# Residual-load semaphores, the query-weight load slice and the zeroing of the attention weight tails in the hybrid attention/conv/FFN block

A Trainium2 kernel in raw Bass, reviewed for correctness before it was run.

## The reference

~~~python
import math
import jax, jax.numpy as jnp
from jax import lax
import numpy as np
D_MODEL = 1024
BATCH = 1
SEQ = 1024
DEPTH = 1
CHUNK = 64
N_META = 16
N_SB_HEADS = 8
SB_HEAD_DIM = 64
SB_WIDTH = N_SB_HEADS * SB_HEAD_DIM
CONV_CHANNELS = 512
CONV_KERNEL = 31
MIX_WIDTH = SB_WIDTH + CONV_CHANNELS
IN_COLS = 3 * SB_WIDTH + 2 * CONV_CHANNELS
D_FF = ((8 * D_MODEL // 3 + 255) // 256) * 256
QUERY_BLOCK = 128
EPS = 1e-6
kernel_name = "hybrid_stickbreak_conformer_conv_block"
def _rmsnorm(x, g):
    xf = x.astype(jnp.float32)
    y = xf * lax.rsqrt(jnp.mean(xf * xf, axis=-1, keepdims=True) + EPS)
    return (y * g.astype(jnp.float32)).astype(x.dtype)
def _layernorm(x, g, b):
    xf = x.astype(jnp.float32)
    mu = jnp.mean(xf, axis=-1, keepdims=True)
    var = jnp.mean(jnp.square(xf - mu), axis=-1, keepdims=True)
    y = (xf - mu) * lax.rsqrt(var + EPS)
    return (y * g.astype(jnp.float32) + b.astype(jnp.float32)).astype(x.dtype)
def _stick_breaking_attention(q, k, v):
    b, l, h, dh = q.shape
    n_blocks = -(-l // QUERY_BLOCK)
    lp = n_blocks * QUERY_BLOCK
    pad = [(0, 0), (0, lp - l), (0, 0), (0, 0)]
    q = jnp.pad(q, pad)
    k = jnp.pad(k, pad)
    v = jnp.pad(v, pad)
    scale = 1.0 / math.sqrt(dh)
    q_blocks = q.reshape(b, n_blocks, QUERY_BLOCK, h, dh).transpose(1, 0, 2, 3, 4)
    starts = jnp.arange(n_blocks, dtype=jnp.int32) * QUERY_BLOCK
    key_pos = jnp.arange(lp, dtype=jnp.int32)
    def one_block(args):
        qi, start = args
        z = jnp.einsum('bqhd,bkhd->bhqk', qi, k).astype(jnp.float32) * scale
        t = start + jnp.arange(QUERY_BLOCK, dtype=jnp.int32)
        mask = key_pos[None, :] < t[:, None]
        log_beta = jax.nn.log_sigmoid(z)
        log_1m_beta = jnp.where(mask, jax.nn.log_sigmoid(-z), 0.0)
        rev = lax.cumsum(log_1m_beta, axis=3, reverse=True)
        excl = jnp.concatenate([rev[..., 1:], jnp.zeros_like(rev[..., :1])], axis=-1)
        w = jnp.where(mask, jnp.exp(log_beta + excl), 0.0)
        return jnp.einsum('bhqk,bkhd->bqhd', w.astype(v.dtype), v)
    out = lax.map(one_block, (q_blocks, starts))
    out = out.transpose(1, 0, 2, 3, 4).reshape(b, lp, h, dh)
    return out[:, :l]
def _conformer_conv(a, gate, dw_w, dw_b, ln_g, ln_b):
    u = a * jax.nn.sigmoid(gate)
    c = u.shape[-1]
    u = lax.conv_general_dilated(
        u, dw_w.astype(u.dtype)[:, None, :], window_strides=(1,),
        padding=[(CONV_KERNEL - 1, 0)],
        dimension_numbers=('NWC', 'WIO', 'NWC'), feature_group_count=c)
    u = u + dw_b.astype(u.dtype)
    u = _layernorm(u, ln_g, ln_b)
    return jax.nn.silu(u)
def setup_inputs(seed: int = 0) -> dict:
    key = jax.random.key(seed)
    ks = jax.random.split(key, 16)
    f32 = jnp.float32
    nrm = lambda k, shape, s: jax.random.normal(k, shape, f32) * s
    return {
        "x": jax.random.normal(ks[0], (BATCH, SEQ, D_MODEL), f32),
        "meta_tokens": nrm(ks[1], (N_META, D_MODEL), 1.0),
        "mix_norm_g": 1.0 + nrm(ks[2], (DEPTH, D_MODEL), 0.02),
        "w_in": nrm(ks[3], (DEPTH, D_MODEL, IN_COLS), D_MODEL ** -0.5),
        "conv_dw_w": nrm(ks[4], (DEPTH, CONV_KERNEL, CONV_CHANNELS), CONV_KERNEL ** -0.5),
        "conv_dw_b": nrm(ks[5], (DEPTH, CONV_CHANNELS), 0.02),
        "conv_ln_g": 1.0 + nrm(ks[6], (DEPTH, CONV_CHANNELS), 0.02),
        "conv_ln_b": nrm(ks[7], (DEPTH, CONV_CHANNELS), 0.02),
        "w_out": nrm(ks[8], (DEPTH, MIX_WIDTH, D_MODEL), MIX_WIDTH ** -0.5),
        "ffn_norm_g": 1.0 + nrm(ks[9], (DEPTH, D_MODEL), 0.02),
        "w_gate": nrm(ks[10], (DEPTH, D_MODEL, D_FF), D_MODEL ** -0.5),
        "w_up": nrm(ks[11], (DEPTH, D_MODEL, D_FF), D_MODEL ** -0.5),
        "w_down": nrm(ks[12], (DEPTH, D_FF, D_MODEL), D_FF ** -0.5),
        "final_norm_g": 1.0 + nrm(ks[13], (D_MODEL,), 0.02),
    }
def reference(x, meta_tokens, mix_norm_g, w_in, conv_dw_w, conv_dw_b, conv_ln_g, conv_ln_b,
              w_out, ffn_norm_g, w_gate, w_up, w_down, final_norm_g):
    b = x.shape[0]
    meta = jnp.broadcast_to(meta_tokens.astype(x.dtype)[None], (b, N_META, D_MODEL))
    h = jnp.concatenate([meta, x], axis=1)
    l = h.shape[1]
    for i in range(DEPTH):
        hn = _rmsnorm(h, mix_norm_g[i])
        proj = jnp.einsum('bld,dc->blc', hn, w_in[i])
        q, k, v, ca, cg = jnp.split(
            proj, [SB_WIDTH, 2 * SB_WIDTH, 3 * SB_WIDTH, 3 * SB_WIDTH + CONV_CHANNELS], axis=-1)
        heads = lambda t: t.reshape(b, l, N_SB_HEADS, SB_HEAD_DIM)
        attn = _stick_breaking_attention(heads(q), heads(k), heads(v)).reshape(b, l, SB_WIDTH)
        conv = _conformer_conv(ca, cg, conv_dw_w[i], conv_dw_b[i], conv_ln_g[i], conv_ln_b[i])
        mixed = jnp.concatenate([attn, conv], axis=-1)
        h = h + jnp.einsum('blc,cd->bld', mixed, w_out[i])
        hn = _rmsnorm(h, ffn_norm_g[i])
        g = jnp.einsum('bld,df->blf', hn, w_gate[i])
        u = jnp.einsum('bld,df->blf', hn, w_up[i])
        h = h + jnp.einsum('blf,fd->bld', jax.nn.silu(g) * u, w_down[i])
    h = _rmsnorm(h, final_norm_g)
    return h[:, N_META:]
_drawn_inputs = setup_inputs
def setup_inputs(seed=0):
    import zlib
    import numpy as np
    out = dict(_drawn_inputs(seed))
    spreads = {}
    factors = {'mix_norm_g': 4.137,
     'conv_dw_b': 3.813,
     'conv_ln_g': 15.863,
     'conv_ln_b': 36.056,
     'ffn_norm_g': 4.37,
     'final_norm_g': 20.543}
    for name, (base, spread) in spreads.items():
        noise = np.random.default_rng([zlib.crc32(name.encode()), seed]).standard_normal(out[name].shape)
        drawn = base * np.exp(spread * noise) if base else spread * noise
        out[name] = __import__('jax').numpy.asarray(drawn.astype(out[name].dtype))
    for name, factor in factors.items():
        out[name] = (out[name] * factor).astype(out[name].dtype)
    return out
~~~

## The kernel before

This version failed with a semaphore race:

~~~text
SemaphoreRace: SP (I-182) increments semaphore 154:xres_loaded from 16 to 32 and is not ordered after DVE (I-2112)'s wait for it >= 16, which can be met by SP (I-180) (incremented it to 16) and also by this update: on hardware the wait may pass after either.
~~~

Parts that the change does not touch are left out, as marked.

~~~python
import math
from contextlib import ExitStack
import concourse.bass as bass
from concourse import mybir
F32 = mybir.dt.float32
F32R = mybir.dt.float32r
BF16 = mybir.dt.bfloat16
ALU = mybir.AluOpType
ACT = mybir.ActivationFunctionType
P = 128
BANK = 512
PASSES = ((0, 0), (0, 1), (1, 0))
def hybrid_block(nc, x, meta_tokens, mix_norm_g, w_in, conv_dw_w, conv_dw_b, conv_ln_g, conv_ln_b,
                 w_out, ffn_norm_g, w_gate, w_up, w_down, final_norm_g, out, v_dram):
    D = x.shape[2]
    L = x.shape[1]
    META = meta_tokens.shape[0]
    T = META + L
    KD = D // P
    TILES = L // P
    CONV_K, CH = conv_dw_w.shape[1], conv_dw_w.shape[2]
    FF = w_gate.shape[2]
    CHUNKS = FF // P // 2
    SB = w_out.shape[1] - CH
    DH = 64
    PAIRS = SB // (2 * DH)
    KB = T // P + 1
    PAD = CONV_K - 1 - META
    SCALE = 1.0 / math.sqrt(DH)
    EPS = 1e-6
    assert PAIRS == CH // P == 4 and TILES == 8 and KD == 8
    w_in_t = w_in[0].rearrange("(k p) c -> p k c", p=P)
    w_out_t = w_out[0].rearrange("(k p) c -> p k c", p=P)
    w_gate_t = w_gate[0].rearrange("(k p) c -> p k c", p=P)
    w_up_t = w_up[0].rearrange("(k p) c -> p k c", p=P)
    w_down_t = w_down[0].rearrange("(f p) c -> p f c", p=P)
    Q0, K0, V0, CA0, CG0 = 0, SB, 2 * SB, 3 * SB, 3 * SB + CH
    W3 = 2 * (-(-T // 6))
    ALL_TOKENS = [(g * W3, min(W3, T - g * W3)) for g in range(3)]
    OUT_TOKENS = [(META + g * BANK, BANK) for g in range(L // BANK)]
    UNITS = [(h, i) for h in range(2) for i in range(TILES)]
    def width(i):
        return META + P * (i + 1)
    def z_chunks(i):
        w = width(i)
        n = -(-w // BANK)
        c = max(2 * (-(-w // (2 * n))), 256)
# ... lines 48 to 56 left out
    CZ, CT = counted(z_chunks), counted(t_banks)
    NZ, NT, NU, NG = CZ[-1], CT[-1], len(UNITS), len(UNITS) // 4
    assert NZ % 2 == 0 and NT % 4 == 0
    GROUPS = ([("k", g) for g in range(3)] + [("q", g) for g in range(2)]
              + [("cg", g) for g in range(3)] + [("ca", g) for g in range(3)])
    FIRST = 5
    DVE_G = {("k", g): g for g in range(3)} | {("q", g): 3 + g for g in range(2)} | {("ca", g): 5 + g for g in range(3)}
    NP = CONV_K + 3
    ctx = ExitStack()
    with ctx:
        def sem(name):
            return ctx.enter_context(nc.semaphore(name))
        def region(name, size, *stages):
            found = []
            for tensors in stages:
                with ExitStack() as stack:
                    for n, shape, dt in tensors:
                        found.append(stack.enter_context(nc.sbuf_tensor(n, shape, dt)))
            ctx.enter_context(nc.sbuf_tensor(name, [P, size], F32))
            return found
        (hn_hi, hn_lo, wo_hi, wo_lo, gu1_hi, gu1_lo, wd_hi, wd_lo, wd_raw, act_hi, act_lo, sil, prod) = region(
# ... lines 78 to 80 left out
            [("gu1_hi", [P, 2, KD, P], F32R), ("gu1_lo", [P, 2, KD, P], F32R),
             ("wd_hi", [P, 2, D], F32R), ("wd_lo", [P, 2, D], F32R), ("wd_raw", [P, 2, D], F32),
             ("act_hi", [P, 2, L], F32R), ("act_lo", [P, 2, L], F32R),
             ("sil", [P, L], F32), ("prod", [P, L], F32)])
        (xin, xnorm, g1b, v_stage, qst, kd, wbeta, gq, w_t, vs, hn2_hi, hn2_lo) = region(
            "region2", 2 * KD * L,
            [("xin", [P, 2, D], F32), ("xnorm", [P, 2, D], F32), ("g1b", [P, D], F32),
             ("v_stage", [P, 2, SB], F32)],
            [("qst", [P, 2, L], F32R), ("kd", [P, 2, 2, T], F32R), ("wbeta", [P, 3, KB * P], F32),
             ("gq", [P, 3, T], F32), ("w_t", [P, 4, 4, P], F32), ("vs", [P, KB, P], F32)],
            [("hn2_hi", [P, KD, L], F32R), ("hn2_lo", [P, KD, L], F32R)])
        (wv_hi, wv_lo, mix) = region(
            "region3", KD * L,
            [("wv_hi", [P, KD, SB], F32R), ("wv_lo", [P, KD, SB], F32R)],
            [("mix", [P, TILES, KD, P], F32)])
        (wp_hi, wp_lo, ms_hi, ms_lo, xn2, g2b, ost, gfb) = region(
            "region4", 4 * KD * P,
            [("wp_hi", [P, 2, KD, P], F32R), ("wp_lo", [P, 2, KD, P], F32R)],
            [("ms_hi", [P, 2, 4, P], F32R), ("ms_lo", [P, 2, 4, P], F32R), ("xn2", [P, D], F32),
             ("g2b", [P, D], F32)],
            [("ost", [P, 2, D], F32), ("gfb", [P, D], F32)])
        (par_nat, u_pad, u_next, acc, gu0_hi, gu0_lo) = region(
            "region5", PAD + 2 * T + 2 * L,
            [("par_nat", [NP, CH], F32)],
            [("u_pad", [P, PAD + T], F32), ("u_next", [P, T], F32), ("acc", [P, 2, L], F32)],
            [("gu0_hi", [P, 2, KD, P], F32R), ("gu0_lo", [P, 2, KD, P], F32R)])
        def keep(name, shape, dt):
            return ctx.enter_context(nc.sbuf_tensor(name, shape, dt))
        raw = keep("raw", [P, 2, KD * P], F32)
        ones = keep("ones", [P, 1], F32)
        ident = keep("ident", [P, P], F32)
        ident_bf = keep("ident_bf", [P, P], BF16)
        mask_bf = keep("mask_bf", [P, P], BF16)
        par = keep("par", [P, 4, NP], F32)
        parp = keep("parp", [P, NP], F32)
        half = keep("half", [P, 1], F32)
        sumsq = keep("sumsq", [P, 3 * (TILES + 1)], F32)
        var = keep("var", [P, 3 * (TILES + 1)], F32)
        rstd = keep("rstd", [P, 3 * (TILES + 1)], F32)
        bn6 = keep("bn6", [P, 6], F32)
        bn2 = keep("bn2", [P, 2 * TILES], F32)
        ln_var = keep("ln_var", [P, TILES], F32)
        ln_rstd = keep("ln_rstd", [P, TILES], F32)
        ps = ctx.enter_context(nc.psum_tensor("ps", [P, 8, BANK], F32))
        PJ, Z, TB, PV = 0, 2, 4, 6
        gu_hi, gu_lo = [gu0_hi, gu1_hi], [gu0_lo, gu1_lo]
        par_loaded, g1_loaded, g2_loaded, gf_loaded = sem("par_loaded"), sem("g1_loaded"), sem("g2_loaded"), sem("gf_loaded")
        x_loaded = [sem("x_loaded0"), sem("x_loaded1")]
        consts, par_t, par_ready = sem("consts"), sem("par_t"), sem("par_ready")
        x_sumsq, x_var, x_rstd, xn_ready = sem("x_sumsq"), sem("x_var"), sem("x_rstd"), sem("xn_ready")
        xt_ready, xhi_ready, xlo_ready = sem("xt_ready"), sem("xhi_ready"), sem("xlo_ready")
        raw_loaded = [sem("raw_loaded0"), sem("raw_loaded1")]
        whi_done, wlo_done = sem("whi_done"), sem("wlo_done")
        v_ready, v_copied = sem("v_ready"), sem("v_copied")
        v_stored = [sem("v_stored0"), sem("v_stored1")]
        pj_ready, pj_free_dve, pj_free_act = sem("pj_ready"), sem("pj_free_dve"), sem("pj_free_act")
        pj_hi = sem("pj_hi")
        k_dup, v_loaded, v_zeroed = sem("k_dup"), sem("v_loaded"), sem("v_zeroed")
        u_zeroed, u_ready, conv_step = sem("u_zeroed"), sem("u_ready"), sem("conv_step")
        z_ready, z_free, scanned, w_ready = sem("z_ready"), sem("z_free"), sem("scanned"), sem("w_ready")
        tail_zeroed, t_ready, t_copied, pv_used, pv_evac = sem("tail_zeroed"), sem("t_ready"), sem("t_copied"), sem("pv_used"), sem("pv_evac")
        ln_t, ln_stat, ln_agg, ln_var_s, ln_rstd_s, ln_norm = sem("ln_t"), sem("ln_stat"), sem("ln_agg"), sem("ln_var_s"), sem("ln_rstd_s"), sem("ln_norm")
        ln_back, ln_silu, ms_hi_s, ms_lo_s, ms_used = sem("ln_back"), sem("ln_silu"), sem("ms_hi_s"), sem("ms_lo_s"), sem("ms_used")
        xres_loaded, wo_ready, h_ready = sem("xres_loaded"), sem("wo_ready"), sem("h_ready")
        h_sumsq, h_var, h_rstd, hn_ready = sem("h_sumsq"), sem("h_var"), sem("h_rstd"), sem("hn_ready")
        ht_ready, hhi_ready, hlo_ready = sem("ht_ready"), sem("hhi_ready"), sem("hlo_ready")
        wd_loaded, dhi_done, dlo_done = sem("wd_loaded"), sem("dhi_done"), sem("dlo_done")
        g_ready, u_ready2, silu_done, prod_done = sem("g_ready"), sem("u_ready2"), sem("silu_done"), sem("prod_done")
        act_hi_s, act_lo_s, d_ready, d_added = sem("act_hi_s"), sem("act_lo_s"), sem("d_ready"), sem("d_added")
        o_sumsq, o_var, o_rstd, o_ready = sem("o_sumsq"), sem("o_var"), sem("o_rstd"), sem("o_ready")
        o_stored = [sem("o_stored0"), sem("o_stored1")]
        block = ctx.enter_context(nc.Block())
        CH_V, CH_CG0, CH_CA0, CH_K0, CH_Q0 = 0, 4, 5, 6, 7
        CH_LOOP = 8
        CH_WO = CH_LOOP + 4 * (PAIRS - 1)
        CH_GU = CH_WO + KD
        def pj_bank(kind, g):
            return PJ + GROUPS.index((kind, g)) % 2
        def pj_count(kind, g, p):
            return 6 + 11 * p + GROUPS.index((kind, g)) + 1
        def used_up(kind, p):
            return pj_ready, pj_count(kind, 1 if kind == "q" else 2, p)
        def freed(kind, g, p):
            if kind == "cg":
                return pj_free_act, 3 + 3 * p + g + 1
            return pj_free_dve, 3 + 8 * p + DVE_G[kind, g] + 1
        def tok(kind, g):
            return OUT_TOKENS[g] if kind == "q" else ALL_TOKENS[g]
        def chunk_loaded(j):
            return raw_loaded[j % 2], 16 * (j // 2 + 1)
        @block.sync
        def _(sp):
# ... lines 173 to 186 left out
            def tile_of(slot):
                return raw[:, slot, :].rearrange("p (k c) -> p k c", k=KD)
            def load_tile(j, slot, src_t, col):
                load_chunk(j, tile_of(slot), src_t[:, :, bass.ds(col, P)], slot)
            load_x(0)
            load_x(1)
            for j in range(4):
                if j < 2:
                    sp.dma_start(raw[:, j, :].rearrange("p (k c) -> p k c", k=2),
                                 w_in_t[:, 2 * j:2 * j + 2, V0:V0 + SB]).then_inc(raw_loaded[j], 16)
                else:
                    load_chunk(j, raw[:, j % 2, :].rearrange("p (k c) -> p k c", k=2),
                               w_in_t[:, 2 * j:2 * j + 2, V0:V0 + SB], j % 2)
                load_x(2 + j)
            for t in range(6, TILES + 1):
                load_x(t)
            load_tile(CH_CG0, 0, w_in_t, CG0)
            load_tile(CH_CA0, 1, w_in_t, CA0)
            load_tile(CH_K0, 0, w_in_t, K0)
            load_tile(CH_Q0, 1, w_in_t, Q0)
            sp.wait_ge(v_stored[0], 16 * 5)
            sp.wait_ge(v_stored[1], 16 * 4)
            sp.wait_ge(v_zeroed, 1)
            def pair_loads(p, more):
                if more:
                    load_tile(CH_LOOP + 4 * p, 0, w_in_t, CG0 + P * (p + 1))
                    load_tile(CH_LOOP + 4 * p + 1, 1, w_in_t, CA0 + P * (p + 1))
                else:
                    for k in range(2):
                        load_chunk(CH_WO + k, raw[:, k, :], w_out_t[:, k, :], k)
                sp.wait_ge(pv_used, NT * p)
                FB = T // P
                sp.dma_start(vs[:, 0:FB, :], v_dram[0:FB * P, bass.ds(P * p, P)].rearrange(
                    "(b p) c -> p b c", p=P)).then_inc(v_loaded, 16)
                sp.dma_start(vs[0:T - FB * P, FB, :], v_dram[FB * P:T, bass.ds(P * p, P)]).then_inc(v_loaded, 16)
                sp.wait_ge(pj_free_dve, 3 + 8 * p + 3)
                sp.dma_start(kd[DH:2 * DH, :, :, :].bitcast(F32), kd[0:DH, :, :, :].bitcast(F32)).then_inc(k_dup, 16)
                if more:
                    load_tile(CH_LOOP + 4 * p + 2, 0, w_in_t, K0 + P * (p + 1))
                    load_tile(CH_LOOP + 4 * p + 3, 1, w_in_t, Q0 + P * (p + 1))
            with sp.Fori(0, PAIRS - 1) as p:
                pair_loads(p, True)
            pair_loads(PAIRS - 1, False)
            for k in range(2, KD):
                load_chunk(CH_WO + k, raw[:, k % 2, :], w_out_t[:, k, :], k % 2)
            sp.wait_ge(*used_up("q", PAIRS - 1))
            sp.dma_start(g2b[:, :], ffn_norm_g[0].partition_broadcast(P)).then_inc(g2_loaded, 16)
            load_tile(CH_GU, 0, w_gate_t, 0)
            load_tile(CH_GU + 1, 1, w_up_t, 0)
            for i in range(TILES):
                sp.wait_ge(ms_lo_s, 2 * i + 2)
                sp.dma_start(mix[:, i, :, :].rearrange("p k t -> p (k t)"),
                             x[0, i * P:(i + 1) * P, :]).then_inc(xres_loaded, 16)
            sp.wait_ge(wo_ready, 2 * TILES)
            sp.wait_ge(ht_ready, TILES)
            sp.dma_start(gfb[:, :], final_norm_g.partition_broadcast(P)).then_inc(gf_loaded, 16)
            def ffn_loads(c, more):
                f = 2 * c
                load_tile(CH_GU + 2 * f + 2, 0, w_gate_t, P * (f + 1))
                load_tile(CH_GU + 2 * f + 3, 1, w_up_t, P * (f + 1))
                sp.wait_ge(dlo_done, c)
                sp.dma_start(wd_raw[:, :, :], w_down_t[:, bass.ds(f, 2), :]).then_inc(wd_loaded, 16)
                if more:
                    load_tile(CH_GU + 2 * f + 4, 0, w_gate_t, P * (f + 2))
                    load_tile(CH_GU + 2 * f + 5, 1, w_up_t, P * (f + 2))
            with sp.Fori(0, CHUNKS - 1) as c:
                ffn_loads(c, True)
            ffn_loads(CHUNKS - 1, False)
            for i in range(TILES):
                sp.wait_ge(o_ready, i + 1)
                sp.dma_start(out[0, i * P:(i + 1) * P, :], ost[:, i % 2, :]).then_inc(o_stored[i % 2], 16)
            for s in o_stored:
                sp.wait_ge(s, 16 * TILES // 2)
        @block.gpsimd
        def _(pool):
            pool.memset(ident[:, :], 0.0).then_inc(consts, 1)
            pool.memset(ident_bf[:, :], 0.0).then_inc(consts, 1)
            pool.memset(mask_bf[:, :], -1e30).then_inc(consts, 1)
            pool.memset(half[:, :], -0.5).then_inc(consts, 1)
            pool.memset(ones[:, :], 1.0).then_inc(consts, 1)
            pool.wait_ge(consts, 5)
            pool.affine_select(out=ident[:, :], in_=ident[:, :], compare_op=ALU.not_equal, fill=1.0,
                               base=0, pattern=[[-1, P]], channel_multiplier=1).then_inc(consts, 1)
            pool.affine_select(out=ident_bf[:, :], in_=ident_bf[:, :], compare_op=ALU.not_equal, fill=1.0,
                               base=0, pattern=[[-1, P]], channel_multiplier=1).then_inc(consts, 1)
            pool.affine_select(out=mask_bf[:, :], in_=mask_bf[:, :], compare_op=ALU.is_ge, fill=0.0,
                               base=0, pattern=[[1, P]], channel_multiplier=-1).then_inc(consts, 1)
            def root(src, v, dst, scale, ready, n, v_sem, r_sem):
                pool.wait_ge(ready, n)
                pool.tensor_scalar(v, src, scale, EPS, ALU.mult, ALU.add).then_inc(v_sem, 1)
                pool.wait_ge(v_sem, n)
                rows = src.shape[0]
                pool.tensor_tensor(dst, v, half[0:rows, :], ALU.pow).then_inc(r_sem, 1)
            def x_root(t):
                r = META if t == 0 else P
                root(sumsq[0:r, t:t + 1], var[0:r, t:t + 1], rstd[0:r, t:t + 1], 1.0 / D, x_sumsq, t + 1, x_var, x_rstd)
            def lo(j, slot, dst, hi):
                pool.wait_ge(whi_done, j + 1)
                pool.tensor_tensor(dst, raw[:, slot, :], hi.bitcast(F32), ALU.subtract).then_inc(wlo_done, 1)
            def wp(t, slot):
                return t[:, slot, :, :].rearrange("p k c -> p (k c)")
            def wv(t, j):
                return t[:, 2 * j:2 * j + 2, :].rearrange("p k c -> p (k c)")
            x_root(0)
            x_root(1)
            for t in range(2, TILES + 1):
                if t < 6:
                    lo(t - 2, t % 2, wv(wv_lo, t - 2), wv(wv_hi, t - 2))
                x_root(t)
            for j in (CH_CG0, CH_CA0, CH_K0, CH_Q0):
                lo(j, j % 2, wp(wp_lo, j % 2), wp(wp_hi, j % 2))
            pool.wait_ge(par_ready, 1)
            pool.memset(u_pad[:, 0:PAD], 0.0).then_inc(u_zeroed, 1)
            pool.wait_ge(xlo_ready, TILES + 1)
            pool.wait_ge(v_stored[0], 16 * 5)
            pool.wait_ge(v_stored[1], 16 * 4)
            pool.memset(vs[:, KB - 1, :], 0.0).then_inc(v_zeroed, 1)
            def pair(p, more):
                if more:
                    for n in range(2):
                        lo(CH_LOOP + 4 * p + n, n, wp(wp_lo, n), wp(wp_hi, n))
                for n, (h, i) in enumerate(UNITS):
                    if i < 3:
                        pool.wait_ge(t_ready, NT * p + (CT[n - 2] if n >= 3 else 0))
                        pool.memset(wbeta[:, n % 3, width(i):KB * P], 0.0).then_inc(tail_zeroed, 1)
                    if i == 2 and h == 0 and more:
                        for m in (2, 3):
                            lo(CH_LOOP + 4 * p + m, m % 2, wp(wp_lo, m % 2), wp(wp_hi, m % 2))
            with pool.Fori(0, PAIRS - 1) as p:
                pair(p, True)
            pair(PAIRS - 1, False)
            for k in range(KD):
                lo(CH_WO + k, k % 2, wo_lo[:, k, :], wo_hi[:, k, :])
            for n in range(2):
                lo(CH_GU + n, n, wp(gu0_lo, n), wp(gu0_hi, n))
            for i in range(TILES):
                pool.wait_ge(ln_agg, i + 1)
                pool.tensor_scalar(ln_var[:, i:i + 1], bn2[:, 2 * i + 1:2 * i + 2], 1.0, EPS, ALU.mult, ALU.add).then_inc(ln_var_s, 1)
                pool.wait_ge(ln_var_s, i + 1)
                pool.tensor_tensor(ln_rstd[:, i:i + 1], ln_var[:, i:i + 1], half[:, :], ALU.pow).then_inc(ln_rstd_s, 1)
                if i >= 1:
                    h_root = TILES + i
                    root(sumsq[:, h_root:h_root + 1], var[:, h_root:h_root + 1], rstd[:, h_root:h_root + 1],
                         1.0 / D, h_sumsq, i, h_var, h_rstd)
            n = 2 * TILES
            root(sumsq[:, n:n + 1], var[:, n:n + 1], rstd[:, n:n + 1], 1.0 / D, h_sumsq, TILES, h_var, h_rstd)
            def ffn(c, more):
                f = 2 * c
                for n in range(2):
                    lo(CH_GU + 2 * f + 2 + n, n, wp(gu1_lo, n), wp(gu1_hi, n))
# ... lines 337 to 348 left out
        def _(act):
# ... lines 350 to 417 left out
            def pair(p, more):
# ... lines 419 to 425 left out
                if more:
                    hi(CH_LOOP + 4 * p, 0, wp(0), used_up("k", p))
                for g in range(2):
                    split_hi("q", g, p)
                if more:
                    hi(CH_LOOP + 4 * p + 1, 1, wp(1), used_up("q", p))
                    act.wait_ge(u_ready, 2 * p + 2)
                    sigmoid_gate(p)
                    hi(CH_LOOP + 4 * p + 2, 0, wp(0), used_up("cg", p))
                def sigmoids(n):
                    h, i = UNITS[n]
                    act.wait_ge(t_ready, NT * p + (CT[n - 2] if n >= 3 else 0))
                    chunks = z_chunks(i)
                    for c, (c0, _, used) in enumerate(chunks):
# ... lines 440 to 442 left out
                        act.activation(gq[:, n % 3, c0:c0 + used], zp, ACT.Sigmoid, scale=-SCALE)
                        act.activation(wbeta[:, n % 3, c0:c0 + used], zp, ACT.Sigmoid, scale=SCALE).then_inc(z_free, 1)
                def copy_t(n):
                    for b, blocks in enumerate(t_banks(UNITS[n][1])):
# ... lines 447 to 460 left out
                if more:
                    hi(CH_LOOP + 4 * p + 3, 1, wp(1), used_up("ca", p))
                for n in range(NU):
                    if n + 2 < NU:
# ... lines 465 to 484 left out
            def mix_hi(i, part):
                if i and part == 0:
                    act.wait_ge(ms_used, i)
                if i and part == 1:
                    act.wait_ge(wo_ready, 2 * i)
                if part:
                    act.wait_ge(ln_silu, 4 * (i + 1))
                act.activation(ms_hi[:, part, :, :], mix[:, i, 4 * part:4 * part + 4, :], ACT.Copy).then_inc(ms_hi_s, 1)
            def square_h(i):
                act.wait_ge(h_ready, 2 * (i + 1))
                if i:
                    act.wait_ge(ht_ready, i)
# ... lines 497 to 515 left out
            evac_h(TILES - 1)
            act.wait_ge(wo_ready, 2 * TILES)
            def ffn_hi(j, n, dst, wait):
                hi(j, n, dst[:, n, :, :].rearrange("p k c -> p (k c)"), wait)
# ... lines 520 to 530 left out
                for n in range(2):
                    ffn_hi(CH_GU + 2 * f + 2 + n, n, gu1_hi, None if first else (u_ready2, 2 * f))
                silu(f)
                if more:
                    for n in range(2):
                        ffn_hi(CH_GU + 2 * f + 4 + n, n, gu0_hi, (u_ready2, 2 * f + 2))
                act_split(f, 0, 16 * c)
                act.wait_ge(wd_loaded, 16 * (c + 1))
                act.activation(wd_hi[:, :, :], wd_raw[:, :, :], ACT.Copy).then_inc(dhi_done, 1)
                silu(f + 1)
                act_split(f + 1, 1, 16 * c)
            ffn(0, True, True)
            with act.Fori(1, CHUNKS - 1) as c:
                ffn(c, False, True)
            ffn(CHUNKS - 1, False, False)
            for i in range(TILES):
                act.wait_ge(d_added, 16 * (CHUNKS - 1) + 2 * (i + 1))
                if i == 0:
                    act.wait_ge(hlo_ready, TILES)
                if i >= 2:
                    act.wait_ge(o_stored[i % 2], 16 * (i // 2))
                act.activation(ost[:, i % 2, :], mix[:, i, :, :].rearrange("p k t -> p (k t)"), ACT.Square,
                               accum_out=sumsq[:, 2 * TILES + 1 + i:2 * TILES + 2 + i]).then_inc(o_sumsq, 1)
        @block.vector
        def _(dve):
            dve.wait_ge(consts, 5)
            dve.wait_ge(par_t, 1)
            dve.tensor_copy(par[:, :, :], ps[:, PJ, 0:4 * NP].rearrange("p (c n) -> p c n", c=4)).then_inc(par_ready, 1)
            def norm_x(t):
                r = META if t == 0 else P
                if t == 0:
                    dve.wait_ge(g1_loaded, 16)
                dve.wait_ge(x_rstd, t + 1)
                dve.scalar_tensor_tensor(out=xnorm[0:r, t % 2, :], in0=xin[0:r, t % 2, :], scalar=rstd[0:r, t:t + 1],
                                         in1=g1b[0:r, :], op0=ALU.mult, op1=ALU.mult).then_inc(xn_ready, 1)
            def lo_x(t):
                n, c0 = (META, 0) if t == 0 else (P, META + (t - 1) * P)
                b = (TB, Z)[t % 2]
                dve.wait_ge(xhi_ready, t + 1)
                dve.tensor_tensor(hn_lo[:, :, c0:c0 + n],
                                  ps[:, b:b + 2, :].rearrange("p b (k n) -> p (b k) n", k=4)[:, :, 0:n],
                                  hn_hi[:, :, c0:c0 + n].bitcast(F32), ALU.subtract).then_inc(xlo_ready, 1)
            norm_x(0)
            norm_x(1)
            for t in range(TILES + 1):
                lo_x(t)
                if t + 2 <= TILES:
                    norm_x(t + 2)
            def glu(g, p):
                c0, n = ALL_TOKENS[g]
                dve.wait_ge(pj_ready, pj_count("ca", g, p))
                dve.wait_ge(pj_free_act, 3 + 3 * p + 3)
                dve.tensor_tensor(u_next[:, c0:c0 + n], ps[:, pj_bank("ca", g), 0:n], u_next[:, c0:c0 + n],
                                  ALU.mult).then_inc(pj_free_dve, 1)
            def split_lo(kind, g, p):
                c0, n = tok(kind, g)
# ... lines 587 to 598 left out
            def pair(p, more):
                def tap(j):
                    base = (CONV_K + 1) * p
                    if j == 0:
                        dve.wait_ge(u_ready, 2 * p + 2)
                        dve.tensor_scalar(acc[:, 0, :], u_pad[:, 0:L], parp[:, 0:1], parp[:, CONV_K:CONV_K + 1],
                                          ALU.mult, ALU.add).then_inc(conv_step, 1)
                    elif j == 1:
                        dve.tensor_scalar(acc[:, 1, :], u_pad[:, 1:1 + L], parp[:, 1:2], None, ALU.mult).then_inc(conv_step, 1)
                    elif j < CONV_K:
                        dve.wait_ge(conv_step, base + j - 1)
                        dve.scalar_tensor_tensor(out=acc[:, j % 2, :], in0=u_pad[:, j:j + L], scalar=parp[:, j:j + 1],
                                                 in1=acc[:, j % 2, :], op0=ALU.mult, op1=ALU.add).then_inc(conv_step, 1)
                    else:
                        dve.wait_ge(conv_step, base + CONV_K)
# ... lines 614 to 628 left out
                for n, (h, i) in enumerate(UNITS):
                    w = width(i)
                    if not more:
                        some_taps(2)
                    dve.wait_ge(z_free, NZ * p + CZ[n + 1])
                    dve.tensor_tensor_scan(out=gq[:, n % 3, 0:w][:, ::-1],
                                           data0=gq[:, n % 3, 0:w][:, ::-1], data1=ones_row(w),
                                           initial=1.0, op0=ALU.mult, op1=ALU.mult).then_inc(scanned, 1)
                    dve.wait_ge(scanned, NU * p + n + 1)
                    dve.tensor_tensor(wbeta[:, n % 3, 0:w - 1], wbeta[:, n % 3, 0:w - 1], gq[:, n % 3, 1:w],
                                      ALU.mult).then_inc(w_ready, 1)
                some_taps(CONV_K)
            def ones_row(w):
                return ones[:, 0:1].broadcast_to([P, w])
            with dve.Fori(0, PAIRS - 1) as p:
                pair(p, True)
            pair(PAIRS - 1, False)
            def ln_stats(i):
                dve.wait_ge(ln_t, i + 1)
                dve.bn_stats(bn6[:, :], ps[:, Z, :]).then_inc(ln_stat, 1)
                dve.wait_ge(ln_stat, i + 1)
                dve.bn_aggr(bn2[:, 2 * i:2 * i + 2], bn6[:, :]).then_inc(ln_agg, 1)
            def ln_normalise(i):
                dve.wait_ge(ln_rstd_s, i + 1)
                dve.wait_ge(ln_agg, i + 1)
                dve.tensor_scalar(mix[:, i, 4:8, :].rearrange("p k t -> p (k t)"), ps[:, Z, :],
                                  bn2[:, 2 * i:2 * i + 1], ln_rstd[:, i:i + 1], ALU.subtract, ALU.mult).then_inc(ln_norm, 1)
            def mix_lo(i, part):
                dve.wait_ge(ms_hi_s, 2 * i + part + 1)
                dve.tensor_tensor(ms_lo[:, part, :, :], mix[:, i, 4 * part:4 * part + 4, :],
                                  ms_hi[:, part, :, :].bitcast(F32), ALU.subtract).then_inc(ms_lo_s, 1)
            def residual(i):
                dve.wait_ge(xres_loaded, 16 * (i + 1))
                hrow = mix[:, i, :, :].rearrange("p k t -> p (k t)")
                for dh in range(2):
                    dve.wait_ge(wo_ready, 2 * i + dh + 1)
                    c = slice(dh * BANK, (dh + 1) * BANK)
                    dve.tensor_tensor(hrow[:, c], ps[:, (PJ, PV)[i % 2] + dh, :], hrow[:, c], ALU.add).then_inc(h_ready, 1)
            def norm_h(i):
                if i == 0:
                    dve.wait_ge(g2_loaded, 16)
                dve.wait_ge(h_rstd, i + 1)
                n = TILES + 1 + i
                dve.scalar_tensor_tensor(out=xn2[:, :], in0=mix[:, i, :, :].rearrange("p k t -> p (k t)"),
                                         scalar=rstd[:, n:n + 1], in1=g2b[:, :], op0=ALU.mult, op1=ALU.mult).then_inc(hn_ready, 1)
            def lo_h(i):
                dve.wait_ge(hhi_ready, i + 1)
                dve.tensor_tensor(hn2_lo[:, :, i * P:(i + 1) * P],
                                  ps[:, TB:TB + 2, :].rearrange("p b (k t) -> p (b k) t", k=4),
                                  hn2_hi[:, :, i * P:(i + 1) * P].bitcast(F32), ALU.subtract).then_inc(hlo_ready, 1)
            ln_stats(0)
            mix_lo(0, 0)
            ln_normalise(0)
            mix_lo(0, 1)
            for i in range(TILES):
                if i + 1 < TILES:
                    ln_stats(i + 1)
                    ln_normalise(i + 1)
# ... lines 687 to 696 left out
            def products(f):
                for tg in range(2):
# ... lines 699 to 701 left out
                    dve.wait_ge(act_lo_s, f)
                    dve.tensor_tensor(prod[:, c], sil[:, c], ps[:, Z + tg, :], ALU.mult).then_inc(prod_done, 1)
            def act_low(f, slot):
                dve.wait_ge(act_hi_s, f + 1)
# ... lines 706 to 723 left out
                act_low(f + 1, 1)
            ffn(0, True)
            with dve.Fori(1, CHUNKS) as c:
                ffn(c, False)
            def norm_out(i):
                if i == 0:
                    dve.wait_ge(gf_loaded, 16)
                dve.wait_ge(o_rstd, i + 1)
                n = 2 * TILES + 1 + i
                dve.scalar_tensor_tensor(out=ost[:, i % 2, :], in0=mix[:, i, :, :].rearrange("p k t -> p (k t)"),
                                         scalar=rstd[:, n:n + 1], in1=gfb[:, :], op0=ALU.mult, op1=ALU.mult).then_inc(o_ready, 1)
            c = CHUNKS - 1
            for i in range(TILES):
                for dh in range(2):
                    n = 2 * i + dh
                    s = slice(dh * BANK, (dh + 1) * BANK)
                    hrow = mix[:, i, :, :].rearrange("p k t -> p (k t)")[:, s]
                    dve.wait_ge(d_ready, 16 * c + n + 1)
                    dve.wait_ge(d_added, 16 * c)
                    dve.tensor_tensor(hrow, ps[:, TB + n % 4, :], hrow, ALU.add).then_inc(d_added, 1)
                if i:
                    norm_out(i - 1)
            norm_out(TILES - 1)
        @block.tensor
        def _(pe):
            pe.wait_ge(consts, 8)
            pe.wait_ge(par_loaded, 64)
            for c in range(4):
                last = pe.transpose(ps[:, PJ, c * NP:(c + 1) * NP], par_nat[:, c * P:(c + 1) * P], ident[0:NP, 0:NP])
            last.then_inc(par_t, 1)
            def transpose_x(t):
                r = META if t == 0 else P
                b = (TB, Z)[t % 2]
                pe.wait_ge(xn_ready, t + 1)
                if t >= 2:
                    pe.wait_ge(xlo_ready, t - 1)
                for k in range(KD):
                    last = pe.transpose(ps[:, b + k // 4, (k % 4) * P:(k % 4) * P + r],
                                        xnorm[0:r, t % 2, k * P:(k + 1) * P], ident[0:r, 0:r])
                last.then_inc(xt_ready, 1)
            def project_v(b):
                c0 = min(b * P, T - P)
                if b == 0:
                    pe.wait_ge(wlo_done, 4)
                pe.wait_ge(xlo_ready, min(b + 2, TILES + 1))
                if b >= 2:
                    pe.wait_ge(v_copied, b - 1)
                hn, wv = (hn_hi, hn_lo), (wv_hi, wv_lo)
                for k in range(KD):
                    for s, m in PASSES:
                        last = pe.matmul(ps[:, PV + b % 2, :], hn[s][:, k, c0:c0 + P], wv[m][:, k, :],
# ... lines 775 to 782 left out
            def groups(p, which, loop):
                for kind, g in which:
                    idx = GROUPS.index((kind, g))
                    waits = []
                    if g == 0:
                        if not loop:
                            n = {"cg": CH_CG0, "ca": CH_CA0}[kind]
                        else:
                            n = {"k": CH_K0 + 4 * p, "q": CH_Q0 + 4 * p, "cg": CH_LOOP + 4 * p, "ca": CH_LOOP + 1 + 4 * p}[kind]
                        waits.append((wlo_done, n + 1))
                    if idx >= 2:
# ... lines 794 to 811 left out
            def pair(p, more):
# ... lines 813 to 831 left out
                def transpose_w(n, banks):
                    h, i = UNITS[n]
                    for b in banks:
                        m = CT[n] + b
                        if b == 0:
                            pe.wait_ge(w_ready, NU * p + n + 1)
                            if i < 3:
                                pe.wait_ge(tail_zeroed, 6 * p + 3 * h + i + 1)
                        pe.wait_ge(t_copied, NT * p + max(m - 1, 0))
                        for j, kb in enumerate(t_banks(i)[b]):
                            last = pe.transpose(ps[:, TB + m % 2, j * P:(j + 1) * P],
                                                wbeta[:, n % 3, kb * P:(kb + 1) * P], ident[:, :])
                        last.then_inc(t_ready, 1)
                def attend(n):
# ... lines 846 to 888 left out
            def w_out_part(i, part):
                if i == 0 and part == 0:
                    pe.wait_ge(wlo_done, CH_WO + KD)
                if i >= 2 and part == 0:
                    pe.wait_ge(h_ready, 2 * (i - 1))
                pe.wait_ge(ms_lo_s, 2 * i + part + 1)
                ms, wo = (ms_hi, ms_lo), (wo_hi, wo_lo)
                for dh in range(2):
# ... lines 897 to 902 left out
                    if part:
                        last.then_inc(wo_ready, 1)
                if not part:
                    last.then_inc(ms_used, 1)
# ... lines 907 to 953 left out
            pe.wait_ge(hlo_ready, TILES)
            pe.wait_ge(h_ready, 2 * TILES)
            gate_up(0, 0)
            gate_up(1, 1)
# ... lines 958 to 965 left out
_INS = ["x", "meta_tokens", "mix_norm_g", "w_in", "conv_dw_w", "conv_dw_b", "conv_ln_g", "conv_ln_b", "w_out",
        "ffn_norm_g", "w_gate", "w_up", "w_down", "final_norm_g"]
def kernel(**inputs):
# ... lines 969 to 973 left out
    for name in _INS:
        a = np.ascontiguousarray(inputs[name])
        arrays[f"in_{name}"] = a
        args.append(nc.dram_tensor(f"in_{name}", a.shape, mybir.dt.from_np(a.dtype), kind="ExternalInput").ap())
    x = inputs["x"]
    out = nc.dram_tensor("out", x.shape, F32, kind="ExternalOutput").ap()
    tokens = x.shape[1] + inputs["meta_tokens"].shape[0]
    width = inputs["w_out"].shape[1] - inputs["conv_dw_w"].shape[2]
    v_dram = nc.dram_tensor("v_dram", (tokens, width), F32).ap()
    hybrid_block(nc, *args, out, v_dram)
# ... lines 984 to 986 left out
~~~

## The change

The residual rows of `x` arrive by one DMA per 128-token tile. Their completion is now counted on two semaphores chosen by tile parity, so each wait in `residual` is met only by the DMA it means. The next pair's query weights are addressed through a pre-sliced view, so the loop offset is just `P * p`. The unused tails of `wbeta` are zeroed on GpSimd by multiplying a broadcast zero column by itself, with `zeros` added to the constants and the `consts` waits raised to match.

~~~diff
--- before.py
+++ after.py
@@ -107,8 +107,9 @@
         def keep(name, shape, dt):
             return ctx.enter_context(nc.sbuf_tensor(name, shape, dt))
         raw = keep("raw", [P, 2, KD * P], F32)
         ones = keep("ones", [P, 1], F32)
+        zeros = keep("zeros", [P, 1], F32)
         ident = keep("ident", [P, P], F32)
         ident_bf = keep("ident_bf", [P, P], BF16)
         mask_bf = keep("mask_bf", [P, P], BF16)
         par = keep("par", [P, 4, NP], F32)
@@ -140,9 +141,10 @@
         z_ready, z_free, scanned, w_ready = sem("z_ready"), sem("z_free"), sem("scanned"), sem("w_ready")
         tail_zeroed, t_ready, t_copied, pv_used, pv_evac = sem("tail_zeroed"), sem("t_ready"), sem("t_copied"), sem("pv_used"), sem("pv_evac")
         ln_t, ln_stat, ln_agg, ln_var_s, ln_rstd_s, ln_norm = sem("ln_t"), sem("ln_stat"), sem("ln_agg"), sem("ln_var_s"), sem("ln_rstd_s"), sem("ln_norm")
         ln_back, ln_silu, ms_hi_s, ms_lo_s, ms_used = sem("ln_back"), sem("ln_silu"), sem("ms_hi_s"), sem("ms_lo_s"), sem("ms_used")
-        xres_loaded, wo_ready, h_ready = sem("xres_loaded"), sem("wo_ready"), sem("h_ready")
+        wo_ready, h_ready = sem("wo_ready"), sem("h_ready")
+        xres_loaded = [sem("xres_loaded0"), sem("xres_loaded1")]
         h_sumsq, h_var, h_rstd, hn_ready = sem("h_sumsq"), sem("h_var"), sem("h_rstd"), sem("hn_ready")
         ht_ready, hhi_ready, hlo_ready = sem("ht_ready"), sem("hhi_ready"), sem("hlo_ready")
         wd_loaded, dhi_done, dlo_done = sem("wd_loaded"), sem("dhi_done"), sem("dlo_done")
         g_ready, u_ready2, silu_done, prod_done = sem("g_ready"), sem("u_ready2"), sem("silu_done"), sem("prod_done")
@@ -222,9 +224,9 @@
                 sp.wait_ge(pj_free_dve, 3 + 8 * p + 3)
                 sp.dma_start(kd[DH:2 * DH, :, :, :].bitcast(F32), kd[0:DH, :, :, :].bitcast(F32)).then_inc(k_dup, 16)
                 if more:
                     load_tile(CH_LOOP + 4 * p + 2, 0, w_in_t, K0 + P * (p + 1))
-                    load_tile(CH_LOOP + 4 * p + 3, 1, w_in_t, Q0 + P * (p + 1))
+                    load_tile(CH_LOOP + 4 * p + 3, 1, w_in_t[:, :, Q0 + P:Q0 + SB], P * p)
             with sp.Fori(0, PAIRS - 1) as p:
                 pair_loads(p, True)
             pair_loads(PAIRS - 1, False)
             for k in range(2, KD):
@@ -235,9 +237,9 @@
             load_tile(CH_GU + 1, 1, w_up_t, 0)
             for i in range(TILES):
                 sp.wait_ge(ms_lo_s, 2 * i + 2)
                 sp.dma_start(mix[:, i, :, :].rearrange("p k t -> p (k t)"),
-                             x[0, i * P:(i + 1) * P, :]).then_inc(xres_loaded, 16)
+                             x[0, i * P:(i + 1) * P, :]).then_inc(xres_loaded[i % 2], 16)
             sp.wait_ge(wo_ready, 2 * TILES)
             sp.wait_ge(ht_ready, TILES)
             sp.dma_start(gfb[:, :], final_norm_g.partition_broadcast(P)).then_inc(gf_loaded, 16)
             def ffn_loads(c, more):
@@ -263,9 +265,10 @@
             pool.memset(ident_bf[:, :], 0.0).then_inc(consts, 1)
             pool.memset(mask_bf[:, :], -1e30).then_inc(consts, 1)
             pool.memset(half[:, :], -0.5).then_inc(consts, 1)
             pool.memset(ones[:, :], 1.0).then_inc(consts, 1)
-            pool.wait_ge(consts, 5)
+            pool.memset(zeros[:, :], 0.0).then_inc(consts, 1)
+            pool.wait_ge(consts, 6)
             pool.affine_select(out=ident[:, :], in_=ident[:, :], compare_op=ALU.not_equal, fill=1.0,
                                base=0, pattern=[[-1, P]], channel_multiplier=1).then_inc(consts, 1)
             pool.affine_select(out=ident_bf[:, :], in_=ident_bf[:, :], compare_op=ALU.not_equal, fill=1.0,
                                base=0, pattern=[[-1, P]], channel_multiplier=1).then_inc(consts, 1)
@@ -307,9 +310,10 @@
                         lo(CH_LOOP + 4 * p + n, n, wp(wp_lo, n), wp(wp_hi, n))
                 for n, (h, i) in enumerate(UNITS):
                     if i < 3:
                         pool.wait_ge(t_ready, NT * p + (CT[n - 2] if n >= 3 else 0))
-                        pool.memset(wbeta[:, n % 3, width(i):KB * P], 0.0).then_inc(tail_zeroed, 1)
+                        zero = zeros[:, :].broadcast_to([P, KB * P - width(i)])
+                        pool.tensor_tensor(wbeta[:, n % 3, width(i):KB * P], zero, zero, ALU.mult).then_inc(tail_zeroed, 1)
                     if i == 2 and h == 0 and more:
                         for m in (2, 3):
                             lo(CH_LOOP + 4 * p + m, m % 2, wp(wp_lo, m % 2), wp(wp_hi, m % 2))
             with pool.Fori(0, PAIRS - 1) as p:
@@ -552,9 +556,9 @@
                 act.activation(ost[:, i % 2, :], mix[:, i, :, :].rearrange("p k t -> p (k t)"), ACT.Square,
                                accum_out=sumsq[:, 2 * TILES + 1 + i:2 * TILES + 2 + i]).then_inc(o_sumsq, 1)
         @block.vector
         def _(dve):
-            dve.wait_ge(consts, 5)
+            dve.wait_ge(consts, 6)
             dve.wait_ge(par_t, 1)
             dve.tensor_copy(par[:, :, :], ps[:, PJ, 0:4 * NP].rearrange("p (c n) -> p c n", c=4)).then_inc(par_ready, 1)
             def norm_x(t):
                 r = META if t == 0 else P
@@ -657,9 +661,9 @@
                 dve.wait_ge(ms_hi_s, 2 * i + part + 1)
                 dve.tensor_tensor(ms_lo[:, part, :, :], mix[:, i, 4 * part:4 * part + 4, :],
                                   ms_hi[:, part, :, :].bitcast(F32), ALU.subtract).then_inc(ms_lo_s, 1)
             def residual(i):
-                dve.wait_ge(xres_loaded, 16 * (i + 1))
+                dve.wait_ge(xres_loaded[i % 2], 16 * (i // 2 + 1))
                 hrow = mix[:, i, :, :].rearrange("p k t -> p (k t)")
                 for dh in range(2):
                     dve.wait_ge(wo_ready, 2 * i + dh + 1)
                     c = slice(dh * BANK, (dh + 1) * BANK)
@@ -745,9 +749,9 @@
                     norm_out(i - 1)
             norm_out(TILES - 1)
         @block.tensor
         def _(pe):
-            pe.wait_ge(consts, 8)
+            pe.wait_ge(consts, 9)
             pe.wait_ge(par_loaded, 64)
             for c in range(4):
                 last = pe.transpose(ps[:, PJ, c * NP:(c + 1) * NP], par_nat[:, c * P:(c + 1) * P], ident[0:NP, 0:NP])
             last.then_inc(par_t, 1)
~~~

## The check

The check is the build for the chip, then a run in the instruction-level simulator with its race detector on. The run must end, and the outputs must be finite and agree with the reference within bounds. The ways it can end:

A. it passes
B. a data race: two accesses to the same memory (SBUF, PSUM or DRAM) that nothing orders, a PSUM bank conflict among them
C. a semaphore race: a wait that different increments can meet, or an increment or clear that is not ordered with a wait and can change what the wait sees
D. deadlock or hang: instructions wait on each other for ever, whether the build finds the cycle, the simulator stops, or the run times out
E. NaN or inf turns up in an output or on the way
F. wrong values: finite, but they differ from the reference by more than the check allows
G. a read of memory that was never written or still holds another tile's data, or an access out of bounds
H. the build refuses the kernel: no space, an operand or instruction that the hardware rules do not allow, or a check of the builder such as low-precision accumulation
I. the chip stops the program with an error

## The review, before the run

**Residual semaphores.** The old race came from tile 1's DMA being issued on the same semaphore with nothing ordering it after DVE's wait for tile 0. The Trainium skill's DMA page explains why this matters: a DMA raises its semaphore in up to 16 separate steps, so two in flight can jointly satisfy a threshold.

- Tiles 0, 2, 4, 6 now use `xres_loaded[0]` and tiles 1, 3, 5, 7 use `xres_loaded[1]`.
- `residual(i)` waits for `16 * (i // 2 + 1)`: 16, 16, 32, 32, 48, 48, 64, 64. Each semaphore gets four DMAs, 64 in total, so the counts match.
- The next DMA on a semaphore is tile i+2. SP first waits `ms_lo_s >= 2 * (i + 2) + 2`, which is `mix_lo(i+2, 1)`.
- The prologue does `mix_lo(0, ·)` and loop trip i prepares tile i+1, so `mix_lo(i+2, 1)` belongs to DVE trip i+1. `residual(i)` belongs to trip i, so its wait comes first in DVE order.
- ACT supports this spacing: `mix_hi(i, 1)` waits `wo_ready, 2 * i`, so the preparation cannot run two tiles ahead.

The trip body that places `residual` is not shown, so this is the place that deserves the least trust.

**The residual write into `mix[:, i]`.** Its earlier readers include `mix_hi` on ACT and `mix_lo` on DVE. `mix_lo` waits on `ms_hi_s` and SP waits on `ms_lo_s`, so both reads are finished. This is unchanged.

**`consts`.** There are six memsets, then Pool waits for 6, then three `affine_select` bring the count to 9. DVE waits for 6 and PE for 9. Only Pool increments it. Pool's own wait for 6 also orders the `zeros` memset before every later Pool read of it.

**Tail zeroing.**
- `KB * P` is 1152 and `width(i)` is 144, 272, 400, so the broadcasts are 1008, 880 and 752 wide and match the destinations.
- 0 × 0 is finite because `zeros` is initialised.
- A step-0 broadcast of a `[P, 1]` column is already used by `ones_row`, and Pool `tensor_tensor` on fp32 is used by `lo`.
- The `t_ready` wait before each write is the same. For n = 8 it waits for the transposes through unit 5, the previous user of slot 2.
- `tail_zeroed` still rises six times per pair, matching `6 * p + 3 * h + i + 1`.

**Query weights.** `Q0` is 0, so the view covers columns 128 to 512. `P * p` for p = 0, 1, 2 selects 128, 256 and 384 as before. The last slice ends at 384 of 384, in bounds. Chunk number and slot are unchanged.

**Space.** The five regions and `raw` take about 206,000 bytes per partition and the small tensors about 2 KiB. That fits the roughly 208 KiB the skill's SBUF page gives as usable. One more semaphore makes 82 here; the reported index 154 for the 55th puts the last near 181, under 256.

**Code after the old stopping point.** The earlier run stopped at the residual race, so the later phases have not been exercised.
- `wd_loaded`: the next DMA needs `dlo_done, c`, which follows ACT's wait through `dhi_done`.
- `o_stored`: store i+2 needs `o_ready`, which follows ACT's `o_stored` wait for that slot.
- `gfb` overlays `xn2` only after `ht_ready, TILES`. `ost` overlays `ms_hi` and `ms_lo` after `wo_ready, 2 * TILES`.
- FFN counts: 22 column tiles, 11 chunks, and the last load is tile 21.
- `sumsq` columns 0–8, 9–16 and 17–24 are disjoint within 27.
- FFN PSUM: `products` reads up at `Z + tg` (banks 2–3) and the final adds read down at `TB + n % 4` (banks 4–7). PE waits `h_ready, 2 * TILES` and `hlo_ready, TILES` before the first gate.

**Numerics.** Weights and activations are split into high and low parts with three passes. The change alters no value.

Chances: A 0.64, B 0.08, C 0.09, D 0.05, E 0.01, F 0.07, G 0.02, H 0.03, I 0.01.

Forecast: A

## The result

The version passed the check.

## Why

**Residual loads.** The earlier run names the fault. On the single `xres_loaded`, SP's second load (16 to 32) was not ordered after DVE's wait for 16, so either load could meet that wait. The loop `for i in range(TILES)` is plain Python, so those two loads are tiles 0 and 1. The gate for tile 1 is `sp.wait_ge(ms_lo_s, 2 * i + 2)` = 4, the end of `mix_lo(1, 1)`. The race report means that this point is not behind the wait in `residual(0)`. One tile of distance was therefore too little.

After the change, `xres_loaded[i % 2]` takes tiles 0, 2, 4, 6 or 1, 3, 5, 7. The next increment of a semaphore is tile i+2's, which SP issues after `ms_lo_s` reaches 2i + 6, the end of `mix_lo(i+2, 1)`. That must follow the wait in `residual(i)` in DVE's order. The trip body is partly left out, but the detector accepted the order in this run. The thresholds `16 * (i // 2 + 1)` are 16, 16, 32, 32, 48, 48, 64, 64, and each semaphore ends at 64.

A small slip would be to split the semaphore but keep `16 * (i + 1)`. Tile 1 would then wait for 32 on `xres_loaded[1]`, which needs tile 3's load, and SP holds that load back for `mix_lo(3, 1)`, which by the order above comes after that wait. The run would hang there, although 32 is below the total of 64 (not run).

**Constants.** Six memsets and three `affine_select` make 9 on `consts`. Pool waits for 6, DVE for 6, PE for 9. Leaving PE at 8 would have let it pass after only two of the three selects, before the one that writes `mask_bf` had signalled (not run). Pool's wait for 6 also places the `zeros` memset before every later Pool read of `zeros`.

**Tails of `wbeta`.** The destination `width(i):KB * P` has 1008, 880 and 752 columns for i = 0, 1, 2, and `broadcast_to([P, KB * P - width(i)])` gives the same. Zero times an initialised zero is finite.

The guard before the write is unchanged. Unit 8 reuses slot 2 of unit 5 and waits for `CT[6]`, the transposes through unit 5. Units 0 to 2 wait for `NT * p`, all earlier pairs. The readers wait for `6 * p + 3 * h + i + 1`, and six increments per pair match it. In the printed lines DVE writes `wbeta` only below column `width(i)` and ACT writes only the chunks of `z_chunks(i)`, whose end is left out, so no other write to the tail of that unit is seen.

**Query weights.** With `Q0` = 0, the view `w_in_t[:, :, Q0 + P:Q0 + SB]` starts at column 128 and `P * p` adds 0, 128, 256. The columns begin at 128, 256, 384, as before, and the last slice ends at the view's edge of 384. Keeping `P * (p + 1)` on the cut view would have skipped a block and run past the edge at p = 2 (not run).

**What is not settled.** The failing run reports only the race. Nothing shows whether the old memset or the old query offset caused any trouble, and no run takes these changes one at a time.

## On a chip

Nothing shown ran on a chip, so timing there and the agreement of values are open. The Trainium skill's page "ScalarE: Activation LUTs" says sigmoid comes from fitted tables with a 40-ULP generation budget, and nothing shown compares the simulator's sigmoid with those tables. How the chip rounds the `F32R` splits is likewise supported by nothing shown.

## The review in hindsight

The forecast was right. The deciding step was to take the semaphore's next increment as tile i+2's, gate it through `ms_lo_s >= 2 * (i + 2) + 2`, and check that the eight thresholds end at the 64 that each semaphore receives. It also marked the left-out trip body as the least certain place, which is fair.

One supporting step is stated without its full chain: "so the preparation cannot run two tiles ahead". `mix_hi(i+2, 1)` waits for `wo_ready` 2i + 4, the projection of tile i+1. The PE part of tile i+1 waits, from tile 2 on, for `h_ready` 2i, which is `residual(i-1)`. That `h_ready` wait alone shows `residual(i-1)` finished, not `residual(i)`. The order that matters comes from DVE's own program order, which the review gave first and with which the pass agrees. The printed Pool loop points the same way: `ln_rstd` of tile i+2, which `ln_normalise(i+2)` waits for, follows Pool's wait for `h_sumsq` i + 1, and `square_h(i)`, whose end is left out but which appears to raise that count, waits for `h_ready` 2 * (i + 1).

## What to carry to other kernels

When several DMAs count on one semaphore, find for each wait the next increment that could also meet it, and the line that holds that increment back until the wait has passed or the loads it counts have landed. Splitting by parity moves that increment one step further away; check that the existing gates cover the new distance, and recompute every threshold as the count of loads on that semaphore up to the one meant; staying under the total is not enough. When a constant is added to a counted setup phase, recheck every waiter on every engine, not only the one next to the new line.
